# A change to a kernel

A Trainium2 kernel in Tile. Each change is traced through the code before it is run; then its result is given, and at the end why.

## The inputs

From the reference program:

~~~python
D_MODEL = 2048
BATCH = 1
SEQ = 256
DEPTH = 1
GRID_W = 64
CTX_LEN = 256
EPS = 1e-6
A_WIDTH = D_MODEL // 2
A_HEAD = 64
A_HEADS = A_WIDTH // A_HEAD
A_DECAY_RANK = 64
A_ICLR_RANK = 64
A_LN_EPS = 64e-5
B_WIDTH = D_MODEL // 2
B_HEADS = 4
B_KEY = B_WIDTH // 2
B_DK = B_KEY // B_HEADS
B_DV = B_WIDTH // B_HEADS
B_GATE_RANK = 16
B_GATE_NORM = 16.0
B_CHUNK = 64
IN_SIZES = (3 * A_WIDTH, A_WIDTH, 2 * A_DECAY_RANK, 2 * A_ICLR_RANK,
            B_KEY, B_KEY, B_WIDTH, B_WIDTH, 2 * B_GATE_RANK, D_MODEL, D_MODEL)
P_IN = 3 * A_WIDTH + A_WIDTH + 2 * A_DECAY_RANK + 2 * A_ICLR_RANK + 2 * B_KEY + 2 * B_WIDTH + 2 * B_GATE_RANK + 2 * D_MODEL
kernel_name = "hybrid_rwkv7_gla_gated_dit_layer"
_first_inputs = setup_inputs
_narrow_inputs = setup_inputs
~~~

The reference program's inputs, by name, type and shape:

~~~text
x: float32 [1, 256, 2048]
c: float32 [1, 2048]
ctx: float32 [1, 256, 2048]
c_ctx: float32 [2048]
w_mod: float32 [1, 2048, 6144]
b_mod: float32 [1, 6144]
norm_g: float32 [1, 2048]
w_in: float32 [1, 2048, 11552]
conv_w: float32 [1, 3, 3, 3072]
a_w0: float32 [1, 2, 1024]
a_w2: float32 [1, 2, 64, 1024]
a_a0: float32 [1, 2, 1024]
a_a2: float32 [1, 2, 64, 1024]
a_k_k: float32 [1, 1024]
a_k_a: float32 [1, 1024]
a_r_k: float32 [1, 16, 64]
a_lnx_g: float32 [1, 1024]
a_lnx_b: float32 [1, 1024]
b_gk_w2: float32 [1, 2, 16, 512]
b_gk_b: float32 [1, 2, 512]
b_norm_g: float32 [1, 256]
w_a: float32 [1, 1024, 2048]
w_b: float32 [1, 1024, 2048]
w_out: float32 [1, 2048, 2048]
final_g: float32 [2048]
~~~

## The kernel

This version passes the check below. Parts that the changes do not touch are left out, as marked.

~~~python
from contextlib import ExitStack
import concourse.bass as bass
import concourse.tile as tile
from concourse import mybir
from concourse.masks import make_identity
F32 = mybir.dt.float32
F32R = mybir.dt.float32r
BF = mybir.dt.bfloat16
I32 = mybir.dt.int32
AF = mybir.ActivationFunctionType
OP = mybir.AluOpType
AX = mybir.AxisListType
PSUM = bass.MemoryType.PSUM
D = 2048
P = 128
KT = D // P
C_R, C_K, C_V, C_ZA, C_LW, C_LA = 0, 1024, 2048, 3072, 4096, 4224
C_Q, C_KB, C_VB, C_ZB, C_LG, C_GA, C_GB = 4352, 4864, 5376, 6400, 7424, 7456, 9504
KDEC = 0.6065306597126334 * 0.5
PAR = {}
# ... lines 21 to 28 left out
        per = 0
# ... lines 30 to 58 left out
class Claim:
    def __init__(self, group, shape, name, *deps):
        self.group, self.shape, self.name, self.deps = group, shape, name, deps
class Issue:
# ... lines 63 to 67 left out
        self.at, self.rd, self.rings, self.free_at, self.tracks = {}, {}, {}, {}, []
# ... lines 69 to 77 left out
    def box(ap):
        st, n = ap.ap[0]
        p0, c0 = divmod(ap.offset, st) if st else (0, ap.offset)
# ... lines 81 to 150 left out
    def tile(self, pool, shape, dt, name, tag, bufs):
        r = self.rings.setdefault((pool.name, tag), [])
        x = pool.tile(shape, dt, name=name, tag=tag, bufs=bufs)
        if len(r) >= bufs:
            self.free_at[x.tensor.name] = self.rd.get(r[-bufs], 0.0)
        r.append(x.tensor.name)
        return x
    def keep(self, x):
        self.kept[x.tensor.name] = {}
        return x
    def bank(self, group):
# ... lines 162 to 170 left out
    def rel(self, x):
        nm = x.tensor.name
        b = self.bank_of.pop(nm)
        self.busy.discard(b)
        self.bank_free[b] = self.rd.get(nm, 0.0)
    def spawn(self, prio, gen, name=""):
        self.n += 1
        tr = [prio, self.n, gen, None, name, 0.0, None]
        self.tracks.append(tr)
        self.tracks.sort(key=lambda x: (x[0]() if callable(x[0]) else x[0], x[1]))
        self.step(tr, None)
# ... lines 182 to 249 left out
        self.__dict__.update(iss=iss, eng=eng, key=key, lazy=lazy)
# ... lines 251 to 262 left out
        self.iss, self.pool, self.name = iss, pool, pool.name
    def tile(self, shape, dt, name, tag=None, bufs=1):
        if tag is None:
            return self.pool.tile(shape, dt, name=name)
        return self.iss.tile(self.pool, shape, dt, name, tag, bufs)
# ... lines 268 to 272 left out
def hybrid_layer(tc, a, out):
    nc = tc.nc
    es = ExitStack()
    with es:
        es.enter_context(tc.manual_schedule())
        cp = es.enter_context(tc.tile_pool(name="const", bufs=1))
        ps = es.enter_context(tc.tile_pool(name="ps", bufs=1, space=PSUM))
        wp = es.enter_context(tc.tile_pool(name="w", bufs=1))
        dp = es.enter_context(tc.tile_pool(name="spill", bufs=1, space=bass.MemoryType.DRAM))
        global ISS
        iss = ISS = Issue(ps, {"acc": (0, 1, 2, 3), "pa": (4, 5, 6, 7), "gg": (4, 5, 6, 7), "st": (2,), "u1": (3,), "py": (4,),
                         "g3": (5, 6, 7), "o2": (2, 3),
                         "f4": (0, 1, 2, 3, 4, 5), "s2": (6, 7),
                         "xp": (0, 1, 2, 3, 4, 5, 7)})
        rel = iss.rel
        engs = (nc.vector, "dve"), (nc.scalar, "act"), (nc.gpsimd, "pool"), (nc.tensor, "pe"), (nc.sync, "dma")
        V, S, G, T, Q = (Eng(iss, e, k, False) for e, k in engs)
        DV, AC, PO, PE, DM = (Eng(iss, e, k, True) for e, k in engs)
        w_in = a["w_in"][0]
        w_mod = a["w_mod"][0]
        CTX, LAT, ALL = slice(0, 256), slice(256, 512), slice(0, 512)
        hes = ExitStack()
        hp = Pool(iss, hes.enter_context(tc.tile_pool(name="h", bufs=1, side="right")))
        hH = hp.tile([P, KT, 512], F32R, name="hH")
        hL = hp.tile([P, KT, 512], F32R, name="hL")
# ... lines 298 to 300 left out
        groups = [names[:4], names[4:], "c0", "c1"]
# ... lines 302 to 308 left out
        sp = Pool(iss, ses.enter_context(tc.tile_pool(name="start", bufs=1)))
# ... lines 310 to 312 left out
        def load_vec(g, col):
            st = sp.tile([P, P], F32, name="vst", tag="vst", bufs=4)
            n, c0 = 0, col
# ... lines 316 to 330 left out
        def load_x(tt):
            xt = sp.tile([P, D], F32, name="xt", tag="xt", bufs=4)
            src = a["ctx"][0] if tt < 2 else a["x"][0]
            Q.dma_start(xt, src[(tt % 2) * P:(tt % 2) * P + P, :])
            xts.append(xt)
# ... lines 336 to 338 left out
        for x in later:
            Q.dma_start(*x)
        later.clear()
        wms = []
        KGROUPS = [(k, 2) for k in range(0, KT, 2)]
        wm_order = [(P * b0, nk * P, r) for k0, nk in KGROUPS for b0 in (k0, 16 + k0) for r in range(2 * nk)]
        def load_wm():
# ... lines 346 to 353 stand in the diff
        for tt in range(2, 4):
            load_x(tt)
        for g in groups[1:]:
            col = load_vec(g, col)
        for _ in range(6):
            load_wm()
        ident = cp.tile([P, P], F32, name="ident")
        make_identity(nc, ident)
        J = sp.tile([P, 64], F32, name="J")
        K = sp.tile([P, 64], F32, name="K")
        m_ab = cp.tile([P, 2, 2, 64], F32, name="m_ab")
        m_r = cp.tile([P, 2, 2, 64], F32, name="m_r")
        m_g = hp.tile([P, 2, 64], F32, name="m_g")
        bo = cp.tile([P, P], F32, name="bo")
        G.memset(bo, 0.0)
# ... lines 369 to 388 left out
        def vec_block(k):
            st, n, c0 = vst[k]
            pt = yield Claim("gg", [P, P], "vpt", st)
# ... lines 392 to 446 left out
        jobs = []
        state = {}
        class Job:
            def __init__(self, src, chunks, accs, mm, done, gate=None, half_gate=None, take=None, skip=False, hold=None):
                self.src, self.chunks, self.accs, self.mm, self.done = src, chunks, accs, mm, done
                self.gate, self.half_gate = gate, half_gate
                self.take, self.skip, self.hold = take, skip, hold
                self.pos, self.tiles, self.left = 0, None, 2 * len(chunks)
        halves = []
        st = {"job": None, "raws": 0}
# ... lines 457 to 476 left out
        iss.dbg = dbg
# ... lines 478 to 543 left out
        def add_cm(src, c0, which, sl, prio, fn, take=None, skip=False, bank="acc"):
# ... lines 545 to 559 left out
        DONE = set()
        xT = sp.tile([P, KT, 512], F32, name="xT")
        def norm_track():
# ... lines 563 to 567 left out
            rs = yield from rsqrt(sp, ss, [P, 4], "rx")
            for q in range(4):
                for tt in range(4):
                    iss.spawn(2, flip_track(q, tt, rs), "flip")
        def flip_track(q, tt, rs):
            x = xts[tt][:, 512 * q:512 * q + 512]
            yield DV.tensor_scalar(x, x, rs[:, tt:tt + 1], None, op0=OP.mult)
            pt = yield Claim("xp", [P, 4, P], "xpt", x)
            yield [PE.transpose(pt[:, k, :], x[:, k * P:k * P + P], ident) for k in range(4)]
            yield (AC.copy if (q + tt) % 4 else DV.tensor_copy)(xT[:, 4 * q:4 * q + 4, tt * P:tt * P + P], pt)
            rel(pt)
            DONE.add(("x", q, tt))
        def mod_track():
            yield lambda: "cs" in DONE
            n = 0
            for k0, nk in KGROUPS:
                for b0 in (k0, 16 + k0):
                    pg = yield Claim("s2", [P, nk * P], "pg", wms[n])
                    for r in range(2 * nk):
                        wm = wms[n]
                        yield [PE.matmul(pg[32 * k:32 * k + 32, :], cs[:, 4 * r + k, :], wm[:, k, :],
                                         start=r == 0, stop=r == 2 * nk - 1) for k in range(4)]
                        load_wm()
                        n += 1
                    iss.spawn(0, mod_block(pg, b0, nk), "mod")
        def mod_block(pg, b0, nk):
            gv = sp.tile([P, nk * P], F32, name="gv", tag="gv", bufs=1)
            yield AC.copy(gv, pg)
            rel(pg)
            pt = yield Claim("s2", [P, nk, 4, 32], "pm", gv)
            yield [PE.transpose(pt[:, j].rearrange("p g m -> p (g m)"), gv[:, j * P:j * P + P], ident) for j in range(nk)]
            mv = modv[:, b0:b0 + nk, :]
            yield DV.tensor_reduce(mv, pt[:, :, :, 0:2].rearrange("p j g m -> p j m g"), axis=AX.X, op=OP.add)
            rel(pt)
            yield DV.tensor_tensor(mv, mv, vv("b_mod", b0, nk)[:, :, None].to_broadcast([P, nk, 2]), op=OP.add)
            DONE.add(("mod", b0))
        def mod_cols(group, gv, w, b0, nk):
            pm = yield Claim(group, [P, nk, 2], "pm", gv)
            yield [PE.matmul(pm[:, j, :], gv[:, j * P:j * P + P], w, start=True, stop=True) for j in range(nk)]
            yield DV.tensor_tensor(modv[:, b0:b0 + nk, :], pm, vv("b_mod", b0, nk)[:, :, None].to_broadcast([P, nk, 2]),
                                   op=OP.add)
            rel(pm)
            DONE.add(("mod", b0))
        def apply_track():
            for k0, nk in KGROUPS:
                yield lambda: ("mod", k0) in DONE and ("mod", 16 + k0) in DONE and all(("x", k0 // 4, t) in DONE for t in range(4))
                sc = sp.tile([P, 4, 2], F32, name="sc", tag="sc", bufs=2)[:, 0:nk, :]
                yield DV.scalar_tensor_tensor(sc, modv[:, 16 + k0:16 + k0 + nk, :], 1.0,
                                              vv("norm_g", k0, nk)[:, :, None].to_broadcast([P, nk, 2]),
# ... lines 617 to 674 left out
        def tg_track(acc, j, i):
# ... lines 676 to 679 left out
            rel(acc)
            yield DM.dma_start(tgs[j][i], tg)
            S_tg.n += 1
            DONE.add(("tg", j, i))
        gl = {}
        def gk_track(h, gp):
            yield lambda: "lg" in DONE and (h == 0 or ("gla1", h - 1) in DONE)
            w2p = gl["w2p"]
            for d in range(2):
                for g in range(4):
                    Q.dma_start(w2p[32 * g + 16 * d:32 * g + 16 * d + 16, d, :], a["b_gk_w2"][0, d][:, P * h:P * h + P])
            ge = gp.tile([P, 2, 512], F32, name="ge", tag="ge", bufs=1)
            gm = gp.tile([P, 2, 512], F32, name="gm", tag="gm", bufs=1)
            for d in range(2):
                pg = yield Claim("gg", [P, 512], "pgk", gl["lg"], w2p)
                yield PE.matmul(pg, w2p[:, d, :], gl["lg"], start=True, stop=True)
                b = vv("b_gk_b", 4 * d + h)
                yield AC.activation(ge[:, d, :], pg, AF.Abs, bias=b)
                yield DV.tensor_scalar(gm[:, d, :], pg, b, 0.0, op0=OP.add, op1=OP.min)
                rel(pg)
# ... lines 700 to 704 left out
        def gla_track(h, gp):
# ... lines 706 to 709 left out
            for d in range(2):
                gi = gm[:, d, :]
# ... lines 712 to 727 left out
                bt = gp.tile([P, 4], F32, name="bt", tag="bt", bufs=2)
# ... lines 729 to 778 left out
            at = gp.tile([P, 2, 64], F32, name="at", tag="at", bufs=1)
            yield DV.tensor_tensor(at, am[:, :, 0, :], am[:, :, 1, :], op=OP.add)
            ons = []
            for tt in range(2):
# ... lines 783 to 793 left out
                on = gp.tile([P, 256], F32, name="on", tag="on", bufs=2)
# ... lines 795 to 797 left out
                rs = yield from rsqrt(gp, sq, [P, 1], "ro")
                yield DV.tensor_scalar(on, po, rs, None, op0=OP.mult)
                rel(po)
                ons.append(on)
            DONE.add(("gla1", h))
            for j in range(2):
                yield lambda: ("b", 2 * h + j) in szs
                pT = yield Claim("gg", [P, 2, P], "pT", *ons)
                yield [PE.transpose(pT[:, tt, :], ons[tt][:, j * P:j * P + P], ident) for tt in range(2)]
# ... lines 807 to 809 left out
                rel(pT)
                yield DM.dma_start(yb[:, 2 * h + j, :], sz)
                S_sz.n += 1
# ... lines 813 to 823 stand in the diff
                yield b[i:i + n]
        def ch(ap):
# ... lines 826 to 831 stand in the diff
            wl = fp.tile([P, 2, 2, P], F32, name="wl", tag="wl", bufs=1)
            for i, nm in enumerate(("a_w2", "a_a2")):
                for hf in range(2):
                    Q.dma_start(wl[half(hf), i], a[nm][0][:, :, P * p:P * p + P].rearrange("d r c -> r d c"))
# ... lines 836 to 838 left out
            yield [PO.tensor_tensor(wL[half(d)], wl[half(d), :, d, :], wH[half(d), :, d, :], op=OP.subtract) for d in range(2)]
            def low_rank(o, i, d):
                return [PE.matmul(o, wH[:, i, d, :], low[:, i, d, :], start=True, stop=False),
                        PE.matmul(o, wL[half(d), i, :], low[half(d), i, d, :], start=False, stop=True)]
            kc = fp.tile([P, 512], F32, name="kc", tag="kc", bufs=1)
            Q.dma_start(kc, kv[p][0])
            ar = RW["ar"]
            sq = iss.tile(fp, [P, 512], F32, "sq", "t0", 2)
            yield AC.activation(sq, kc, AF.Square, scale=vv("a_k_k", p))
            pq = yield Claim("g3", [P, 512], "pq", sq)
            yield PE.matmul(pq, bo, sq, start=True, stop=True)
            rs = iss.tile(fp, [P, 512], F32, "rs", "t0", 2)
            yield [AC.activation(rs, pq, AF.Ln, bias=e12), AC.activation(rs, rs, AF.Exp, scale=-0.5)]
            rel(pq)
# ... lines 853 to 859 stand in the diff
                dr = slice(64 * d, 64 * d + 64)
                pw = yield Claim("g3", [P, 512], "pw", wL, wH)
                yield low_rank(pw, 0, d)
# ... lines 863 to 865 left out
                pal = yield Claim("g3", [P, 512], "pal", wL, wH)
                yield low_rank(pal, 1, d)
                yield DV.tensor_scalar(tw, tw, 1.0, None, op0=OP.add)
                C = iss.tile(fp, [P, 512], F32, "C", "C", 1)
                yield chunk_cumsum(C, tw, d == 1)
# ... lines 871 to 880 left out
                yield [AC.activation(inc, ch(C), AF.Exp, scale=-KDEC), AC.activation(C, C, AF.Exp, scale=KDEC)]
                t1 = iss.tile(fp, [P, 512], F32, "t1", "t2", 1)
                yield DV.scalar_tensor_tensor(t1, ta, 1.0, kn, op0=OP.add, op1=OP.mult)
                for g in range(2):
                    e4 = end[:, 4 * g:4 * g + 4]
# ... lines 886 to 911 stand in the diff
        def bv_track(p, xp, rc, rk):
            k0 = rk
            yield DV.scalar_tensor_tensor(rk, rc, vv("a_r_k", p), k0, op0=OP.mult, op1=OP.mult)
            S_rc.n += 1
            yield lambda: (p < 2 or ("post", p - 2) in DONE) and ("vc", p) in DONE
            vc = RW["vc", p]
            pb = yield Claim("g3", [P, 256], "pb", rk)
            yield PE.matmul(pb, bo, rk, start=True, stop=True)
            bv = xp.tile([P, 256], F32, name="bv", tag="bv", bufs=2)
            yield DV.tensor_tensor(bv, pb, vc[:, LAT], op=OP.mult)
            rel(pb)
            RW[p]["bv"] = bv
            DONE.add(("bv", p))
            DONE.add(("fe", p))
        def v_track(p, fp):
            yield lambda: p == 0 or ("vdone", p - 1) in DONE and ("bv", p - 1) in DONE
# ... lines 928 to 997 stand in the diff
                tm = fp.tile([P, 256], F32, name="tm", tag="tm", bufs=PAR.get("tmb", 2))
                tv = tm[hs, 0:n * j].rearrange("p (a b) -> p a b", b=j)
                yield PO.tensor_tensor(tv, M[:, j + 1:32, j:j + 1].to_broadcast([64, n, j]),
                                       M[:, j:j + 1, 0:j].to_broadcast([64, n, j]), op=OP.mult)
# ... lines 1002 to 1004 left out
            pH = yield Claim("g3", [P, 16, 32], "pH", Lin)
            hq = int(PAR.get("hq", 16))
            for u in range(0, 16, hq):
                yield [PE.matmul(pH[q, u + x, :], RW["GMo"][q, u + x, :], RW["Lin"][q, u + x, :], start=True, stop=True,
                                 tile_position=(q.start, q.start)) for x in range(hq) for q in qs]
            yield AC.copy(GMo, pH[hs])
            rel(pH)
            W = RW["Lin"].rearrange("p a b -> p (a b)").rearrange("p (i u) -> p u i", u=32)
            yield DV.transpose(W[hs].rearrange("p u i -> p i u"), M)
            pZ = yield Claim("g3", [P, 16, 32], "pZ", GMo, Lin)
            for u in range(0, 16, hq):
                yield [PE.matmul(pZ[64 * hd:64 * hd + 32, u + x, :], RW["GMo"][qs[hd], u + x, :], W[qs[hd], 16 + u + x, :],
                                 start=True, stop=True, tile_position=(qs[hd].start, 64 * hd)) for x in range(hq) for hd in range(2)]
            yield lambda: p < 2 or ("sc1", p - 2) in DONE
            for hd in range(2):
                for blk in range(2):
                    r = slice(64 * hd + 32 * blk, 64 * hd + 32 * blk + 32)
                    yield (DV.tensor_copy if hd else AC.copy)(Z[r, :, 32 * blk:32 * blk + 32], W[qs[hd], 16 * blk:16 * blk + 16, :])
                yield (DV.tensor_copy if hd else AC.copy)(Z[64 * hd:64 * hd + 32, :, 32:64], pZ[64 * hd:64 * hd + 32])
            rel(pZ)
            s["Z"] = Z
# ... lines 1026 to 1061 stand in the diff
                if i == 4:
                    pY = yield Claim("py", [P, 4, 64], "pY")
# ... lines 1064 to 1078 stand in the diff
                rel(p1)
                pU = [None, None]
                for hd in range(2):
# ... lines 1082 to 1088 stand in the diff
                yield [PE.matmul(pS[half(hd), d, :], BK[:, hd, i, d, :], UV[:, i, d, hd, :], start=True, stop=True)
                       for d, hd in DH]
                if i >= 4:
                    yield [PE.matmul(pY[half(hd), chunk(i, d) - 4, :], GMr[:, hd, i - 4, d, :], UV[:, i, d, hd, :],
                                     start=False, stop=i == 7, skip_group_check=True) for d, hd in DH]
                Sn = xp.tile([P, 2, 64], F32, name="Sn", tag="Sn", bufs=2)
                if i == 0:
                    yield [DV.tensor_scalar(Sn[:, d, :], pS[:, d, :], Dt[:, i, d:d + 1], None, op0=OP.mult) for d in range(2)]
                else:
                    yield [DV.scalar_tensor_tensor(Sn[:, d, :], pS[:, d, :], Dt[:, i, d:d + 1], SD[:, d, :],
                                                   op0=OP.mult, op1=OP.add) for d in range(2)]
                rel(pS)
# ... lines 1101 to 1107 stand in the diff
            yield DV.tensor_reduce(mu, pY, axis=AX.X, op=OP.add)
            yield DV.tensor_scalar(mu, mu, 1.0 / 64, None, op0=OP.mult)
            xc = xp.tile([P, 4, 64], F32, name="xc", tag="xc", bufs=1)
            yield DV.tensor_tensor(xc, pY, mu[:, :, None].to_broadcast([P, 4, 64]), op=OP.subtract)
            rel(pY)
            xq = xp.tile([P, 4, 64], F32, name="xq", tag="yt", bufs=1)
            DONE.add(("sc", p))
            yield AC.activation(xq, xc, AF.Square)
            var = xp.tile([P, 4], F32, name="var", tag="var", bufs=2)
            yield DV.tensor_reduce(var, xq, axis=AX.X, op=OP.add)
            yield DV.tensor_scalar(var, var, 1.0 / 64, 64e-5, op0=OP.mult, op1=OP.add)
            rl = yield from rsqrt(xp, var, [P, 4], "rl")
            yield DV.tensor_tensor(xc, xc, rl[:, :, None].to_broadcast([P, 4, 64]), op=OP.mult)
            yield lambda: ("a", p) in szs and ("fe", p) in DONE
            pt = yield Claim("g3", [P, 4, 64], "pyt", xc)
# ... lines 1123 to 1125 left out
            yt = xp.tile([P, 256], F32, name="yt", tag="yt", bufs=1)
            yield AC.activation(yt, pt.rearrange("p c t -> p (c t)"), AF.Identity, scale=vv("a_lnx_g", p),
                                bias=vv("a_lnx_b", p))
            rel(pt)
            yield DV.tensor_tensor(yt, yt, s["bv"], op=OP.add)
            yield DV.scalar_tensor_tensor(yt, yt, 0.5, sz, op0=OP.mult, op1=OP.mult)
            S_sz.n += 1
            if p < 7:
                yield DM.dma_start(ya[p], yt)
            else:
                yield from y_split(0, 7, 1, yt[:, None, :])
            DONE.add(("post", p))
        def y_split(i, k, n, y):
            H, L = mg["yH", i][:, k:k + n, :], mg["yL", i][:, k:k + n, :]
            yield AC.copy(H, y)
            yield DV.tensor_sub(L, y, H)
            for j in range(k, k + n):
                DONE.add(("y", i, j))
        NFIRST = 6
        def first_mm(ts, H, L, k0, nk, c0):
            j0 = (c0 - C_K) // P
            for k in range(nk):
                kk = k0 + k
                for j in range(H.shape[2] // P):
                    cc = slice(P * j, P * j + P)
                    yield three(ts[j0 + j], kk, False, H[:, k, cc], L[:, k, cc], hH[:, kk, :], hL[:, kk, :],
                                kk == 0, kk == KT - 1)
        def first_done(ts):
            DONE.add("first")
            for n, j in enumerate((0, 1, 3, 4, 5, 2)):
                iss.spawn(PAR.get("pkv", 8), kv_track(ts[j], j, 0), f"kv{j}")
        jobs.append(Job(w_in, [x for q in range(0, KT, 4) for x in
                               ((q, 2, C_K, 512), (q + 2, 2, C_K, 512), (q, 4, C_K + 512, 256))],
                        [Claim("f4", [P, 512], "acc") for _ in range(NFIRST)], first_mm, first_done,
                        gate=lambda: hready[0] > 1, half_gate=lambda k: lambda: hready[0] >= k))
        def evac(fn, key):
            def g(acc):
                yield fn(acc)
                rel(acc)
                DONE.add(key)
            return g
        def low_track(acc, i):
            t = pools["gla"].tile([P, 512], F32, name="lo", tag="ge", bufs=1)
            yield AC.activation(t, acc, AF.Tanh) if i == 0 else AC.copy(t, acc)
            rel(acc)
            for d in range(2):
                dr = slice(64 * d, 64 * d + 64)
                yield AC.copy(low[dr, i, d, :], t[dr])
                yield DV.tensor_sub(low[64 - 64 * d:128 - 64 * d, i, d, :], t[dr], low[dr, i, d, :])
            DONE.add(("low", i))
        add_cm(w_in, C_LW, "h", ALL, 5, lambda acc: low_track(acc, 0), bank="s2")
        add_cm(w_in, C_LA, "h", ALL, 5, lambda acc: low_track(acc, 1), bank="s2")
        def lg_track(gp):
            wg = gp.tile([P, 2, 512], F32, name="wg", tag="ge", bufs=1)[:, 0, :].rearrange("p (k c) -> p k c", c=32)
            yield DM.dma_start(wg, w_in[:, C_LG:C_LG + 32].rearrange("(k p) c -> p k c", p=P))
            pg = yield Claim("gg", [P, 512], "plg", wg)
            for k in range(0, KT, 4):
                for x in (hH, hL):
                    yield [PE.matmul(pg[32 * g:32 * g + 32, :], wg[:, k + g, :], x[:, k + g, :].bitcast(F32),
                                     start=k == 0 and x is hH, stop=k == KT - 4 and x is hL) for g in range(4)]
# ... lines 1186 to 1227 left out
        def gate_track():
            def load(i):
                n, k = divmod(i, KT)
                gw.append(pools["gla"].tile([P, 512], F32, name="gw", tag="gw", bufs=2))
# ... lines 1232 to 1304 left out
        OUT = [(0, 512), (512, 512), (1024, 512), (1536, 256), (1792, 256)]
        def add_out(n):
            c0, w = OUT[n]
# ... lines 1308 to 1328 left out
        def out_track(n, i, acc):
            mp = mg["p2"]
            c0, w = OUT[n]
# ... lines 1332 to 1353 left out
        lp = Pool(iss, es.enter_context(tc.tile_pool(name="hlat", bufs=1, reuse_waits="tile")))
        low = lp.tile([P, 2, 2, 512], F32R, name="low")
# ... lines 1356 to 1359 left out
        pools["com"] = Pool(iss, es.enter_context(tc.tile_pool(name="com", bufs=1, reuse_waits="tile")))
        S_kv.n = 2
        ges = ExitStack()
        gp = pools["gla"] = Pool(iss, ges.enter_context(tc.tile_pool(name="gla", bufs=1, reuse_waits="tile")))
# ... lines 1364 to 1373 left out
        gl["lg"] = gp.tile([P, 512], F32, name="lg")
        gl["ones"] = one2[:, 0:1].to_broadcast([P, 256])
        iss.spawn(3, lg_track(gp), "lg")
        for h in range(4):
            iss.spawn(3, gk_track(h, gp), f"gk{h}")
            iss.spawn(4, gla_track(h, gp), f"gla{h}")
        iss.run(lambda: all(("kv", p, j) in DONE for p in range(8) for j in range(2))
                and all(("gla", h) in DONE and ("mod", 32 + 4 * h) in DONE for h in range(4)) and "lat" in DONE)
        ges.close()
        hes.close()
        state["b0"] = iss.small
        iss.groups["acc"] = (0, 1)
        xes, fes = ExitStack(), ExitStack()
        xp = Pool(iss, xes.enter_context(tc.tile_pool(name="rwx", bufs=1, reuse_waits="tile")))
        fp = Pool(iss, fes.enter_context(tc.tile_pool(name="rwf", bufs=1, side="right", reuse_waits="tile")))
        ies = ExitStack()
# ... lines 1390 to 1396 stand in the diff
        RW["Z"] = [iss.keep(xp.tile([P, 16, 64], F32, name=f"Z{i}")) for i in range(2)]
# ... lines 1398 to 1407 stand in the diff
            iss.spawn(PAR.get("pgg", 5), gg_track(p, ip, xp), f"gg{p}")
            iss.spawn(3, inv_track(p, ip, xp), f"inv{p}")
            iss.spawn(4, mv_track(p, ip, xp), f"mv{p}")
            iss.spawn(2, sc_track(p, xp), f"sc{p}")
        iss.run(lambda: ("gg", 7) in DONE and ("fe", 7) in DONE)
        fes.close()
        if PAR:
            print("WB", iss.small - state["b0"])
        DONE.add("C")
        p1 = Pool(iss, es.enter_context(tc.tile_pool(name="mrg1", bufs=1, side="right", reuse_waits="tile")))
        mg["tgfree"] = Slots(TG)
        mg["mB"] = p1.tile([P, KT, 256], F32, name="mB")
        mg["yH", 1] = p1.tile([P, 8, 256], F32R, name="yH1")
        mg["yL", 1] = p1.tile([P, 8, 256], F32R, name="yL1")
# ... lines 1422 to 1455 left out
        mg["p0"] = Pool(iss, es.enter_context(tc.tile_pool(name="mrg0", bufs=1, side="right", reuse_waits="tile")))
# ... lines 1457 to 1467 left out
        def tail_prep():
# ... lines 1469 to 1475 left out
            for q in range(4):
# ... lines 1477 to 1479 left out
                pg = yield Claim("g3", [P, 4, P], "pgb")
# ... lines 1481 to 1523 left out
~~~

## The check

Each version is built for the chip and then run in the instruction-level simulator with its race detector on. The run must end, and the outputs must be finite and agree with the reference within bounds. A version can fail by a data race, a semaphore race, a deadlock, NaN or inf, wrong values, a read of memory that it has not written, or a refusal by the build. The simulator fills memory that was never written with NaN and refuses most reads of bytes that still belong to an earlier tile. Tile gives a tile its slot at its first write; tiles of one tag take their slots in the order in which the code first writes them, while other ready work may be reordered; a deadlock over slots is found when the kernel is built. The race detector takes semaphore waits and drains, with what follows from them, as order. Queue order serves between TensorE's matmuls and transposes, except in the row-tile case below; on another engine it does not order a compute instruction's write after an earlier compute instruction's read, whatever the distance. It also counts as data races, when nothing orders them, two engines on one PSUM bank and 32-partition quadrant, reads included; two matmuls from different row tiles of one tiling mode into one bank and quadrant; and two Pool instructions in which different Q7 cores both read or both write the same 16 partitions, the cores being counted from each operand's start partition. A wait on an engine's compute instruction covers its earlier compute instructions. Most reads of SBUF or PSUM bytes last written under another tensor's name are refused, padding included.

## Change 1, to the kernel above

~~~diff
--- before.py
+++ after.py
@@ -346,8 +346,8 @@
             if len(wms) < len(wm_order):
                 c0, w, r = wm_order[len(wms)]
                 wm = sp.tile([P, 1024 // w, w], F32, name="wm", tag="wm", bufs=6)
-                rows = P * 1024 // w
-                Q.dma_start(wm, w_mod[rows * r:rows * r + rows, c0:c0 + w].rearrange("(k p) c -> p k c", p=P))
+                nr = P * 1024 // w
+                Q.dma_start(wm, w_mod[nr * r:nr * r + nr, c0:c0 + w].rearrange("(k p) c -> p k c", p=P))
                 wms.append(wm)
             if later:
                 Q.dma_start(*later.pop(0))
@@ -813,11 +813,6 @@
             DONE.add(("gla", h))
         def chunk(i, d):
             return i if d == 0 else (3 - i if i < 4 else 11 - i)
-        def keys(o, bk, rhs, hd, r, c):
-            if hd == 0:
-                return [PE.matmul(o, bk[r, c].rearrange("p a b -> p (a b)"), rhs, start=True, stop=True)]
-            return [PE.matmul(o[0:64], bk[r, c, 1, :], rhs, start=True, stop=True),
-                    PE.matmul(o[64:128], bk[r, c, 0, :], rhs, start=True, stop=True)]
         def pieces(b, n):
             n = int(n)
             for i in range(0, len(b), n):
@@ -826,6 +821,8 @@
             return ap.rearrange("p (c t) -> p c t", t=64)
         def half(hd):
             return slice(64 * hd, 64 * hd + 64)
+        def rows(p):
+            return half(p % 2), half(1 - p % 2)
         RW = {}
         def fe_track(p, fp, xp):
             yield lambda: p == 0 or ("feat", p - 1) in DONE
@@ -853,7 +850,7 @@
             kn = fp.tile([P, 512], F32, name="kn", tag="kn", bufs=1)
             yield DV.scalar_tensor_tensor(kn, kc, vv("a_k_k", p), rs, op0=OP.mult, op1=OP.mult)
             Dt = xp.tile([P, 8, 2], F32, name="Dt", tag="Dt", bufs=3)
-            yield lambda: p == 0 or ("gg", p - 1) in DONE and ("bv", p - 1) in DONE
+            yield lambda: p == 0 or all((x, p - 1) in DONE for x in ("gg", "bt", "bv"))
             k0 = fp.tile([P, 256], F32, name="k0", tag="k0", bufs=1)
             bks, exps = [], []
             for d in range(2):
@@ -886,26 +883,28 @@
                     yield DV.tensor_copy(Dt[:, 4 * g:4 * g + 4, d], e4 if d == 0 else e4[:, ::-1])
                 bk = iss.tile(fp, [P, 8, 2, 64], F32, "bk", "bk", 2)
                 yield AC.activation(ta, ta, AF.Identity, scale=kah[:, p:p + 1], bias=kai[:, p:p + 1])
-                bo_ = bk[:, :, 0, :] if d == 0 else bk[:, :, 0, ::-1]
+                xb = p % 2
+                bo_ = bk[:, :, xb, :] if d == 0 else bk[:, :, xb, ::-1]
                 yield DV.scalar_tensor_tensor(bo_, ch(t1), -0.5, ch(C), op0=OP.mult, op1=OP.mult)
                 kd = iss.tile(fp, [P, 512], F32, "kd", "t1", 2)
                 yield DV.tensor_tensor(kd, kc, ta, op=OP.mult)
-                yield DV.tensor_tensor(bk[:, :, 1, :], ch(kd), ch(C), op=OP.mult)
+                yield DV.tensor_tensor(bk[:, :, 1 - xb, :], ch(kd), ch(C), op=OP.mult)
                 if d == 0:
                     yield AC.copy(k0, kd[:, LAT])
                 else:
                     yield DV.tensor_tensor(k0, k0, kd[:, LAT], op=OP.add)
                 bks.append(bk)
                 exps.append((inc, exc))
+                iss.spawn(PAR.get("pbt", 5), bt_track(p, d, bk), "bt")
             yield lambda: p == 0 or ("gg", p - 1) in DONE and ("aq", p - 1) in DONE
             kn8 = kn.rearrange("p (h i t) -> p i h t", h=2, t=64)
             for d in range(2):
-                ao = ar[d][:, :, 0:3:2, :] if d == 0 else ar[d][:, ::-1, 0:3:2, ::-1]
+                ao = ar[:, d, :, 0:2, :] if d == 0 else ar[:, d, ::-1, 0:2, ::-1]
                 yield DV.tensor_tensor(ao, kn8, exps[d][1].rearrange("p (h i) t -> p i h t", h=2), op=OP.mult)
             yield lambda: p in rcs
             rc = rcs[p]
             for d in range(2):
-                yield DV.tensor_tensor(ar[d][:, :, 3, :] if d == 0 else ar[d][:, ::-1, 3, :], ch(rc), exps[d][0][:, 4:8, :], op=OP.mult)
+                yield DV.tensor_tensor(ar[:, d, :, 2, :] if d == 0 else ar[:, d, ::-1, 2, :], ch(rc), exps[d][0][:, 4:8, :], op=OP.mult)
             RW.setdefault(p, {}).update(ar=ar, bks=bks, Dt=Dt)
             DONE.add(("feat", p))
             iss.spawn(PAR.get("pbv", 4), bv_track(p, xp, rc, k0), "bv")
@@ -928,70 +927,80 @@
             vc = RW["vc", p] = fp.tile([P, 512], F32, name="vc", tag="vc", bufs=1)
             yield DM.dma_start(vc, kv[p][1])
             DONE.add(("vc", p))
+        def past(p, i):
+            return lambda: p < 2 or ("st", p - 2, i) in DONE
+        def bt_track(p, d, bk):
+            BK = RW["BK"][p % 2]
+            for g in range(2):
+                yield past(p, 4 * g + 3)
+                pt = yield Claim("g3", [P, 4, P], "pbt", bk)
+                yield [PE.transpose(pt[:, n, :], bk[:, 4 * g + n].rearrange("p a b -> p (a b)"), ident) for n in range(4)]
+                o = BK[:, :, 4 * g:4 * g + 4, d, :].rearrange("p h i c -> p i h c")
+                yield AC.copy(o if d == 0 else o[:, ::-1], pt.rearrange("p n (h c) -> p n h c", h=2))
+                rel(pt)
+            DONE.add(("bt", p) if ("bt", p, 1 - d) in DONE else ("bt", p, d))
         def gg_track(p, fp, xp):
             yield lambda: ("feat", p) in DONE
             s = RW[p]
             ar, bks = s["ar"], s["bks"]
             GM, GMr, BK = s["GM"], s["GMr"], s["BK"] = tuple(RW[n][p % 2] for n in ("GM", "GMr", "BK"))
-            def past(i):
-                return lambda: p < 2 or ("st", p - 2, i) in DONE
-            left = [12]
+            left = [6]
             def done():
                 left[0] -= 1
                 if not left[0]:
                     DONE.add(("gg", p))
-            def ev_c(pg, hd, i2):
-                yield DV.tensor_tensor(GM[:, hd, 2 * i2:2 * i2 + 2], pg[:, :, :, 0, :],
-                                       m_ab[:, hd, None].to_broadcast([P, 2, 2, 64]), op=OP.mult)
-                yield AC.copy(BK[:, hd, 2 * i2:2 * i2 + 2], pg[:, :, :, 1, :])
+            def mask(m):
+                return m[:, p % 2, None].to_broadcast([P, 2, 2, 64])
+            def ev_c(pg, i2):
+                for hd in range(2):
+                    yield DV.tensor_tensor(GM[:, hd, 2 * i2:2 * i2 + 2], pg[:, hd], mask(m_ab), op=OP.mult)
                 rel(pg)
                 done()
-            def ev_l(pg, hd, i):
-                yield DV.tensor_tensor(GM[:, hd, 4 + i], pg[:, :, 1, :], m_ab[:, hd], op=OP.mult)
-                yield DV.tensor_tensor(GMr[:, hd, i], pg[:, :, 2, :], m_r[:, hd], op=OP.mult)
-                yield AC.copy(BK[:, hd, 4 + i], pg[:, :, 0, :])
+            def ev_l(pg, i):
+                yield DV.tensor_tensor(GM[:, :, 4 + i], pg[:, :, :, 0, :], mask(m_ab), op=OP.mult)
+                yield DV.tensor_tensor(GMr[:, :, i], pg[:, :, :, 1, :], mask(m_r), op=OP.mult)
                 rel(pg)
                 done()
             for i2 in range(2):
-                yield past(2 * i2 + 1)
+                yield past(p, 2 * i2 + 1)
+                pg = yield Claim("g3", [P, 2, 2, 2, 64], "pgc", *bks, ar)
+                b = []
                 for hd in range(2):
                     r = half(hd)
-                    pg = yield Claim("g3", [P, 2, 2, 2, 64], "pgc", *bks, *ar)
-                    b = []
                     for ii in range(2):
                         for d in range(2):
-                            c = chunk(2 * i2 + ii, d)
-                            b += keys(pg[:, ii, d], bks[d], ar[d][r, 2 * i2 + ii, 0:2, :], hd, r, c)
-                    yield from pieces(b, PAR.get("gq", 99))
-                    iss.spawn(3, ev_c(pg, hd, i2), "evc")
+                            bk = bks[d][r, chunk(2 * i2 + ii, d)]
+                            b += [PE.matmul(pg[half(x), hd, ii, d, :], bk[:, x, :], ar[r, d, 2 * i2 + ii, 0, :], start=True, stop=True)
+                                  for x in range(2)]
+                yield from pieces(b, PAR.get("gq", 99))
+                iss.spawn(3, ev_c(pg, i2), "evc")
             for i in range(4):
-                yield past(4 + i)
+                yield past(p, 4 + i)
+                pg = yield Claim("g3", [P, 2, 2, 2, 64], "pgl", *bks, ar)
+                b = []
                 for hd in range(2):
                     r = half(hd)
-                    pg = yield Claim("g3", [P, 2, 3, 64], "pgl", *bks, *ar)
-                    b = []
-                    for d in range(2):
-                        c = chunk(4 + i, d)
-                        b += keys(pg[:, d], bks[d], ar[d][r, i, 1:4, :], hd, r, c)
-                    yield from pieces(b, PAR.get("gq", 99))
-                    iss.spawn(3, ev_l(pg, hd, i), "evl")
+                    b += [PE.matmul(pg[:, hd, d], bks[d][r, chunk(4 + i, d)].rearrange("p a b -> p (a b)"), ar[r, d, i, 1:3, :],
+                                    start=True, stop=True) for d in range(2)]
+                yield from pieces(b, PAR.get("gq", 99))
+                iss.spawn(3, ev_l(pg, i), "evl")
         def inv_track(p, fp, xp):
             yield lambda: ("gg", p) in DONE and (p < 2 or ("gi", p - 2) in DONE)
             s = RW[p]
             GM, Z = s["GM"], RW["Z"][p % 2]
-            h0 = 64 * (p % 2)
+            h0 = u0 = 64 * (p % 2)
             hs = slice(h0, h0 + 64)
             qs = [slice(h0 + 32 * hd, h0 + 32 * hd + 32) for hd in range(2)]
             Lin, M, GMo = (RW[n][hs] for n in ("Lin", "M", "GMo"))
             for hd in range(2):
                 for blk in range(2):
-                    r = slice(64 * hd + 32 * blk, 64 * hd + 32 * blk + 32)
+                    r = slice(u0 + 32 * blk, u0 + 32 * blk + 32)
                     cc = slice(32 * blk, 32 * blk + 32)
                     yield AC.copy(RW["Lin"][qs[hd]].rearrange("p t u -> p u t")[:, 16 * blk:16 * blk + 16, :],
                                   GM[r, hd, :, :, cc].rearrange("p i d t -> p (i d) t"))
             yield DV.transpose(M.rearrange("p i c -> p (i c)"), Lin.rearrange("p t u -> p (t u)"))
             for hd in range(2):
-                yield AC.copy(RW["GMo"][qs[hd]], GM[64 * hd:64 * hd + 32, hd, :, :, 32:64].rearrange("p i d t -> p (i d) t"))
+                yield AC.copy(RW["GMo"][qs[hd]], GM[u0:u0 + 32, hd, :, :, 32:64].rearrange("p i d t -> p (i d) t"))
             iss.spawn(3, aq_track(p, xp), "aq")
             for j in range(1, 31):
                 n = 31 - j
@@ -1026,36 +1035,36 @@
             DONE.add(("gi", p))
         def aq_track(p, xp):
             s = RW[p]
-            ar, GM = s["ar"], s["GM"]
-            rq = s["rq"] = xp.tile([P, 2, 4, 64], F32, name="rq", tag="rq", bufs=2)
-            for d in range(2):
-                yield DM.dma_start(rq[:, d], ar[d][:, :, 3, :])
-                for hd in range(2):
-                    for g in range(2):
-                        yield DM.dma_start(GM[half(hd), hd, 4 * g:4 * g + 4, d, :], ar[d][half(hd), :, 2 * g, :])
+            ar, GM, rq = s["ar"], s["GM"], RW["rq"]
+            us = rows(p)[0]
+            for hd in range(2):
+                for g in range(2):
+                    for d in range(2):
+                        yield DM.dma_start(GM[us, hd, 4 * g:4 * g + 4, d, :], ar[half(hd), d, :, g, :])
+                yield DM.dma_start(rq[us, :, :, hd, :], ar[half(hd), :, :, 2, :])
             DONE.add(("aq", p))
         def mv_track(p, fp, xp):
             yield lambda: ("vc", p) in DONE
             UV, vc = RW["UV"], RW["vc", p]
+            vs = rows(p)[1]
             for g in range(2):
                 yield lambda: p == 0 or ("st", p - 1, 4 * g + 3) in DONE
                 pV = yield Claim("g3", [P, 2, 2, 64], "pV", vc)
                 yield [PE.transpose(pV[:, x].rearrange("p h v -> p (h v)"), vc[:, 256 * g + P * x:256 * g + P * x + P], ident)
                        for x in range(2)]
-                for hd in range(2):
-                    q = half(1 - hd)
-                    for par in range(2):
-                        i0, i1 = 4 * g + par, 4 * g + 3 - par
-                        yield AC.copy(UV[q, i0:i0 + 3:2, 0, hd, :], pV[half(par), :, hd, :])
-                        yield AC.copy(UV[q, i1 - 2:i1 + 1:2, 1, hd, :], pV[half(par), ::-1, hd, :])
+                for par in range(2):
+                    i0, i1 = 4 * g + par, 4 * g + 3 - par
+                    yield AC.copy(UV[vs, i0:i0 + 3:2, 0], pV[half(par)])
+                    yield AC.copy(UV[vs, i1 - 2:i1 + 1:2, 1], pV[half(par), ::-1])
                 rel(pV)
             DONE.add(("vdone", p))
             DONE.add(("mv", p))
         def sc_track(p, xp):
-            yield lambda: ("gi", p) in DONE and ("aq", p) in DONE and ("mv", p) in DONE and (p == 0 or ("sc", p - 1) in DONE)
+            yield lambda: all((x, p) in DONE for x in ("gi", "aq", "mv", "bt")) and (p == 0 or ("sc", p - 1) in DONE)
             s = RW[p]
-            rq, Dt, GM, GMr, BK, Z = (s[x] for x in ("rq", "Dt", "GM", "GMr", "BK", "Z"))
-            UV = RW["UV"]
+            Dt, GM, GMr, BK, Z = (s[x] for x in ("Dt", "GM", "GMr", "BK", "Z"))
+            UV, rq = RW["UV"], RW["rq"]
+            us, vs = rows(p)
             DH = [(d, hd) for d in range(2) for hd in range(2)]
             pY = Sc = None
             for i in range(8):
@@ -1064,15 +1073,15 @@
                     yield PE.matmul(pY.rearrange("p c v -> p (c v)"), zb[:, 0:P], zb, start=True, stop=False,
                                     skip_group_check=True)
                 p1 = yield Claim("st", [P, 2, 64], "p1", *(UV[:, i, :, hd, :] for hd in range(2)))
-                kr = [slice(0, P) if i else half(1 - hd) for hd in range(2)]
-                b = [PE.matmul(p1[half(hd), d, :], GM[kr[hd], hd, i, d, :], UV[kr[hd], i, d, hd, :], start=True, stop=True)
+                kr = slice(0, P) if i else vs
+                b = [PE.matmul(p1[half(hd), d, :], GM[kr, hd, i, d, :], UV[kr, i, d, hd, :], start=True, stop=True)
                      for d, hd in DH]
                 if i > 0:
                     SD = xp.tile([P, 2, 64], F32, name="SD", tag="SD", bufs=1)
                     b += [AC.activation(SD[:, d, :], Sc[:, d, :], AF.Copy, scale=Dt[:, i, d:d + 1]) for d in range(2)]
                 yield b
                 if i >= 4:
-                    yield [PE.matmul(pY[half(hd), chunk(i, d) - 4, :], rq[half(hd), d, i - 4, :], UV[half(hd), i, d, hd, :],
+                    yield [PE.matmul(pY[half(hd), chunk(i, d) - 4, :], rq[us, d, i - 4, hd, :], UV[us, i, d, hd, :],
                                      start=False, stop=False, skip_group_check=True) for d, hd in DH]
                 R = xp.tile([P, 2, 64], F32, name="R", tag="R", bufs=1)
                 yield AC.copy(R, p1)
@@ -1082,7 +1091,7 @@
                     pU[hd] = yield Claim(("st", "u1")[hd], [P, 2, 64], f"pU{hd}", R)
                 yield [PE.matmul(pU[hd][half(hd), d, :], Z[half(hd), 2 * i + d, :], R[half(hd), d, :], start=True, stop=True)
                        for d, hd in DH]
-                yield [(DV.tensor_copy if hd else AC.copy)(UV[half(hd), i, :, hd, :], pU[hd][half(hd)]) for hd in range(2)]
+                yield [(DV.tensor_copy if hd else AC.copy)(UV[us, i, :, hd, :], pU[hd][half(hd)]) for hd in range(2)]
                 rel(pU[0])
                 rel(pU[1])
                 pS = yield Claim("st", [P, 2, 64], "pSs", *(UV[:, i, :, hd, :] for hd in range(2)))
@@ -1101,7 +1110,7 @@
                 Sc = Sn
                 DONE.add(("st", p, i))
                 if i < 7:
-                    yield [(AC.copy if hd else DV.tensor_copy)(UV[half(hd), i + 1, :, hd, :], Sn[half(hd)]) for hd in range(2)]
+                    yield [(AC.copy if hd else DV.tensor_copy)(UV[us, i + 1, :, hd, :], Sn[half(hd)]) for hd in range(2)]
             DONE.add(("sc1", p))
             yield lambda: p == 0 or ("post", p - 1) in DONE
             mu = xp.tile([P, 4], F32, name="mu", tag="mu", bufs=2)
@@ -1390,7 +1399,8 @@
         ip = Pool(iss, ies.enter_context(tc.tile_pool(name="rwi", bufs=1, reuse_waits="tile")))
         for n, sh in (("Lin", [P, 32, 32]), ("M", [P, 32, 32]), ("GMo", [P, 16, 32])):
             RW[n] = iss.keep(ip.tile(sh, F32, name=n))
-        ar = RW["ar"] = [iss.keep(xp.tile([P, 4, 4, 64], F32, name=f"ar{d}")) for d in range(2)]
+        RW["ar"] = iss.keep(xp.tile([P, 2, 4, 3, 64], F32, name="ar"))
+        RW["rq"] = iss.keep(xp.tile([P, 2, 4, 2, 64], F32, name="rq"))
         for n, sh in (("GM", [P, 2, 8, 2, 64]), ("BK", [P, 2, 8, 2, 64]), ("GMr", [P, 2, 4, 2, 64])):
             RW[n] = [iss.keep(xp.tile(sh, F32, name=f"{n}{i}")) for i in range(2)]
         RW["UV"] = iss.keep(xp.tile([P, 8, 2, 2, 64], F32, name="UV"))
@@ -1398,10 +1408,6 @@
         for z in RW["Z"]:
             for q in (32, 96):
                 G.memset(z[q:q + 32, :, 0:32], 0.0)
-        for d in range(2):
-            for hd in range(2):
-                r = half(hd)
-                G.tensor_copy(ar[d][r, :, 1, :], ident[r, None, 64 * hd:64 * hd + 64].to_broadcast([64, 4, 64]))
         for p in range(8):
             iss.spawn(PAR.get("pfe", 3.5), fe_track(p, fp, xp), f"fe{p}")
             iss.spawn(3, v_track(p, ip), f"v{p}")
~~~

### Trace

1. The hunks in order:
- `load_wm`: local `rows` becomes `nr`.
- `keys` is removed and `rows(p)` added, giving (half(p%2), half(1-p%2)).
- `fe_track`: waits also on ("bt", p-1). `bk` slots are ordered by `xb = p % 2`, `bt_track` is spawned per d, and `ar` is one tile [P,2,4,3,64].
- `bt_track` is new: four transposes per "g3" bank, copied to BK.
- `gg_track`: one bank per chunk (pair) holds both heads, `left` goes 12 to 6, and masks are indexed by p%2.
- `inv_track`: source rows start at `u0`.
- `aq_track`: `rq` becomes a single kept tile, and the DMAs target rows `us`.
- `mv_track`, `sc_track`: UV rows become us/vs for both heads.
- Allocation: `ar` and `rq` in xp; the identity copies are removed.

2. `nr`: for w=256, nr = 128*1024/256 = 512, and rows 512*r to 512*r+512 are read as before. The rename frees the name `rows`; `load_wm` only ever had it as a local. Closed.

3. `ar` indices. Old slots were 0 (context), 1 (identity), 2 (latent), 3 (r). New slots are 0, 1, 2 without the identity. `ao = ar[:, d, :, 0:2, :]` is [P,4,2,64], matching `kn8` (p i h t) and the "p i h t" view of `exps`. r goes to slot 2. Readers: context `ar[r, d, .., 0, :]`, latent `1:3` (N=128), DMAs `g` in 0..1 and slot 2. All three slots are written before ("feat", p). No reader of the identity slot remains. Closed.

4. Masks. Old `keys` put b on rows 0-63 for hd=0 and, by swapping `bk[r,c,1]` first, on rows 64-127 for hd=1. Now p even has xb=0, so b is on rows 0-63; p odd has xb=1, so b is on rows 64-127. `m_ab[:, p % 2]` therefore selects the mask of the same arrangement. `u0 = 64*(p%2)` reads the b rows of GM for both heads. Closed.

5. `bt_track`. Does the transpose give BK the right layout? The input `bk[:, 4g+n]` is 128 partitions (h c) by 128 columns (a b). The output has partitions (a b) and columns (h c), split into `p n h c`. The destination `BK[:, :, 4g:4g+4, d, :]` as `p h i c -> p i h c` is [P,4,2,64]. For d=1 it is reversed within its group, which agrees with `chunk(i,1)` = 3-i or 11-i. The bank takes 4*128 fp32 = 2 KiB, exactly one. Reuse at p+2 waits on `past(p, 4*g+3)`. The last of the two tracks sets ("bt", p), and `sc_track` waits for it. Closed.

6. `rq` lost its two buffers. Can p's DMA overwrite what p-1 still reads? p writes `rq[us]` with us = half(p%2), while p-1 uses the other 64 rows. For p-2, `gg_track(p)` has passed `past(p, 7)`, meaning ("st", p-2, 7), before ("gg", p) and hence before aq. Both heads are written: `rq[us, :, :, hd, :]`, [64,2,4,64] on both sides. Closed.

7. UV. p's `vs` rows are p-1's `us` rows. `mv_track` group g waits on ("st", p-1, 4g+3), and after that mark p-1 only writes chunk 4g+4, outside the group (g=1, i=7 writes none). At i=0 `kr = vs` avoids the unset state; at i=1 `Sn` has been copied to `UV[us, 1]` and the V rows hold `pV`. GM's `us` rows hold the q-side rows by DMA, and `inv_track` spawned aq after its own reads of those rows. Closed.

8. `sc_track` matmuls. At i=0 both heads use `kr = vs`, one row tile, writing half(hd), so different quadrants. The pY product uses `us` for both heads, again one row tile. `pU` has rows half(hd) into half(hd), two different banks. These show no cross-row-tile sharing of a bank and quadrant.

9. `gg_track`, context chunks. The claim now stands above the head loop: `pg = yield Claim("g3", [P, 2, 2, 2, 64], ...)`, 512 fp32, one bank for both heads. The matmul is `PE.matmul(pg[half(x), hd, ii, d, :], bk[:, x, :], ar[r, d, 2 * i2 + ii, 0, :], ...)` with `r = half(hd)`. Trip i2=0, hd=0: lhsT and rhs on partitions 0-63, K=64, row tile 0; x=0 writes partitions 0-63 and x=1 writes 64-127. Eight matmuls. hd=1: operands on partitions 64-127, row tile 64, M=64; x=0 again writes partitions 0-63 of the same bank, at columns 256-511. Does anything order the eighth matmul of hd=0 (x=1, quadrants 2-3, row tile 0) or the seventh (x=0, quadrants 0-1) against the hd=1 matmuls? All sixteen are in one list `b`, and `pieces(b, 99)` yields it whole. There is no wait on a matmul, and no other engine's result, between the heads.

10. Queue order does not serve here: the Trainium skill's PSUM page says different row tiles cannot access the same bank at the same time, leaves the synchronising to software, and reports the collision measured within one bank and quadrant. Disjoint columns do not help, since the bank and quadrant count, not the address. Both heads use K=64, M=64, one tiling mode. In the old code each head claimed its own `pg`, so the two row tiles never met in one bank.

11. The same in the latent loop: `pg[:, hd, d]` with `bks[d][r, ...]` has K=64, M=128, row tiles 0 and 64, all four quadrants of one bank. Trips i=0 through 3 repeat it, for every p from 0 to 7.

12. Remaining places. `ev_c` reads `pg[:, hd]`, [P,2,2,64], against a mask of that shape; `ev_l` takes [P,2,2,64] from `pg[:, :, :, 0, :]`. `left = [6]` equals 2 context plus 4 latent evacuations. One SBUF mask and one PSUM input per VectorE instruction is legal. The Issue class's own ordering lines are left out, and no printed line adds a wait between matmuls in one list.

13. Weighing: layouts, masks, slots and marks agree, so wrong values or a stale read are not expected. The fault is the two row tiles of one mode in one bank and quadrant, first met at p=0, i2=0, between the last matmuls of head 0 and the first of head 1, on every schedule. The forecast is a data race reported on PSUM in `gg_track`.

Verdict before the run: it fails with a data race (chance of passing: 9 in 100).

### Result

The version failed with a data race.

~~~text
PsumBankConflict: PSUM bank conflict (core 0): PE WRITE(pgc_6435) and the earlier PE WRITE(pgc_6435) both use PSUM bank 5, partitions 0-31, and nothing orders them: the earlier instruction is PE instruction #3433 and engine PE is only synchronized with PE instructions through #3385. PSUM collision: two Tensor Engine matmuls from different row tiles (stationary operands at SBUF partitions 0 and 64, tiling mode 64x64) write the same PSUM bank quadrant (partitions 0-63 and 0-63) without ordering. The PE array runs different row tiles of one tiling mode concurrently; on trn2 this is NRT error 1004 (PSUM_COLLISION) at 4 or more fp32 columns per matmul and silently wrong sums at 1-2 columns.
Prior Instruction I-6442 :  PE Matmult out=[dt.float32@pgc_6435_set+192:[[512, 64], [1, 64]]] in=[dt.float32@ar_5889_set+960:[[1536, 64], [1, 64]], dt.float32@bk_6336_set+256:[[1024, 64], [1, 64]]] start_tensor_calc=True stop_tensor_calc=True tile_size=(64, 64) tile_position=(0, 0) 
Current Instruction I-6444 :  PE Matmult out=[dt.float32@pgc_6435_set+256:[[512, 64], [1, 64]]] in=[dt.float32@ar_5889_set+98304:[[1536, 64], [1, 64]], dt.float32@bk_6242_set+65536:[[1024, 64], [1, 64]]] start_tensor_calc=True stop_tensor_calc=True tile_size=(64, 64) tile_position=(64, 0) 
~~~

## Trying a fix

Step 9 found it: I-6442 is head 0's seventh `pgc` matmul (column 192, tile position (0, 0)), and I-6444 is head 1's first (column 256, (64, 0)), both in bank 5. The repair must give each head its own bank, in step 11's latent loop as well.

~~~diff
--- before.py
+++ after.py
@@ -950,39 +950,39 @@
                 if not left[0]:
                     DONE.add(("gg", p))
-            def mask(m):
-                return m[:, p % 2, None].to_broadcast([P, 2, 2, 64])
-            def ev_c(pg, i2):
-                for hd in range(2):
-                    yield DV.tensor_tensor(GM[:, hd, 2 * i2:2 * i2 + 2], pg[:, hd], mask(m_ab), op=OP.mult)
+            def mask(m, n):
+                return m[:, p % 2, None].to_broadcast([P, n, 2, 64])
+            def ev_c(pg, hd):
+                yield DV.tensor_tensor(GM[:, hd, 0:4], pg, mask(m_ab, 4), op=OP.mult)
                 rel(pg)
                 done()
-            def ev_l(pg, i):
-                yield DV.tensor_tensor(GM[:, :, 4 + i], pg[:, :, :, 0, :], mask(m_ab), op=OP.mult)
-                yield DV.tensor_tensor(GMr[:, :, i], pg[:, :, :, 1, :], mask(m_r), op=OP.mult)
+            def ev_l(pg, hd, i2):
+                yield DV.tensor_tensor(GM[:, hd, 4 + 2 * i2:6 + 2 * i2], pg[:, :, :, 0, :], mask(m_ab, 2), op=OP.mult)
+                yield DV.tensor_tensor(GMr[:, hd, 2 * i2:2 * i2 + 2], pg[:, :, :, 1, :], mask(m_r, 2), op=OP.mult)
                 rel(pg)
                 done()
+            for hd in range(2):
+                r = half(hd)
+                yield past(p, 3)
+                pg = yield Claim("g3", [P, 4, 2, 64], "pgc", *bks, ar)
+                b = []
+                for i in range(4):
+                    for d in range(2):
+                        bk = bks[d][r, chunk(i, d)]
+                        b += [PE.matmul(pg[half(x), i, d, :], bk[:, x, :], ar[r, d, i, 0, :], start=True, stop=True)
+                              for x in range(2)]
+                yield from pieces(b, PAR.get("gq", 99))
+                iss.spawn(3, ev_c(pg, hd), "evc")
             for i2 in range(2):
-                yield past(p, 2 * i2 + 1)
-                pg = yield Claim("g3", [P, 2, 2, 2, 64], "pgc", *bks, ar)
-                b = []
+                yield past(p, 5 + 2 * i2)
                 for hd in range(2):
                     r = half(hd)
+                    pg = yield Claim("g3", [P, 2, 2, 2, 64], "pgl", *bks, ar)
+                    b = []
                     for ii in range(2):
-                        for d in range(2):
-                            bk = bks[d][r, chunk(2 * i2 + ii, d)]
-                            b += [PE.matmul(pg[half(x), hd, ii, d, :], bk[:, x, :], ar[r, d, 2 * i2 + ii, 0, :], start=True, stop=True)
-                                  for x in range(2)]
-                yield from pieces(b, PAR.get("gq", 99))
-                iss.spawn(3, ev_c(pg, i2), "evc")
-            for i in range(4):
-                yield past(p, 4 + i)
-                pg = yield Claim("g3", [P, 2, 2, 2, 64], "pgl", *bks, ar)
-                b = []
-                for hd in range(2):
-                    r = half(hd)
-                    b += [PE.matmul(pg[:, hd, d], bks[d][r, chunk(4 + i, d)].rearrange("p a b -> p (a b)"), ar[r, d, i, 1:3, :],
-                                    start=True, stop=True) for d in range(2)]
-                yield from pieces(b, PAR.get("gq", 99))
-                iss.spawn(3, ev_l(pg, i), "evl")
+                        i = 2 * i2 + ii
+                        b += [PE.matmul(pg[:, ii, d], bks[d][r, chunk(4 + i, d)].rearrange("p a b -> p (a b)"), ar[r, d, i, 1:3, :],
+                                        start=True, stop=True) for d in range(2)]
+                    yield from pieces(b, PAR.get("gq", 99))
+                    iss.spawn(3, ev_l(pg, hd, i2), "evl")
         def inv_track(p, fp, xp):
             yield lambda: ("gg", p) in DONE and (p < 2 or ("gi", p - 2) in DONE)
~~~

Each bank now holds one head, hence one row tile: four context chunks, or two latent ones, 512 fp32 either way. Two context and four latent evacuations keep `left = [6]`. `past` now waits for the last chunk of each bank, a mark of p-2 that needs nothing from p, so no deadlock is expected. The masks keep their arrangement. The remaining risk is a second fault in the new `bt_track`, `rq` or UV code, which the first one hid. Chance of passing: 80 in 100.

The patched version passed the check.

The run confirms that giving each head its own bank suffices in both loops; the patched version was not run on a chip. Separate banks are not the only repair, as the plan's "must" has it: a wait between the two heads' matmuls would meet the rule as well. The patch cures the fault and keeps six full banks per p. It gives up some overlap with p-2: context chunks 0 and 1 now wait for ("st", p-2, 3) instead of mark 1, and latent chunks 4 and 6 each wait one mark longer.

## Why change 1 failed

Matmuls of two row tiles of one tiling mode must not write one PSUM bank and quadrant without a wait or an explicit drain between them. The check's text states that queue order does not serve across row tiles, and the Trainium skill's PSUM page leaves that synchronising to software.

Before the change each head claimed its own `pg` inside the `hd` loop, so each bank saw one row tile between claim and `rel`.

A chip would fail too: the PSUM page measured error 1004 at 4 or more columns, and each matmul of the reported pair has 64.

The trace in hindsight. Steps 9 and 10 decided it: they name the shared bank, the two row tiles and the missing wait, and step 9 even names the seventh matmul, which the message reports.

Step 7 is false in "after that mark p-1 only writes chunk 4g+4": after ("st", p-1, 3) the scan still writes UV chunks 4 to 7. Group 0 holds chunks 0 to 3, so its conclusion stands.

Step 12 could not see the left-out Issue lines, which might have added a wait; the message settles that, with PE synchronised only through #3385. The failing run did not report on the latent loop of step 11. The patched version splits that loop as well, so no run tested its fault alone. It keeps the new `ar` slots, the masks chosen by `p % 2`, `bt_track`, the single `rq` and the UV rows, and it passed, which supports the conclusions of steps 3 to 7 in the simulator.

To carry over. When a change merges the PSUM tiles of two matmul groups into one bank, compare the start partitions of their stationary operands: two row tiles of one tiling mode writing one bank and quadrant need a wait or an explicit drain between them, disjoint columns or not.
